# A change to a kernel

A Trainium2 kernel in Tile. Each change is traced through the code before it is run; then its result is given, and at the end why.

## The inputs

From the reference program:

~~~python
D_MODEL = 1024
BATCH = 1
SEQ = 1024
DEPTH = 1
GRID_W = 64
CTX_LEN = 256
RET_HEADS = 8
RET_QK_DIM = 64
RET_V_DIM = 128
RET_QK_WIDTH = RET_HEADS * RET_QK_DIM
RET_V_WIDTH = RET_HEADS * RET_V_DIM
CHUNK = 128
ROPE_BASE = 10000.0
FOURIER_GROUPS = 4
FOURIER_GROUP_DIM = 128
FOURIER_WIDTH = FOURIER_GROUPS * FOURIER_GROUP_DIM
Q_OFF = 0
K_OFF = Q_OFF + RET_QK_WIDTH
V_OFF = K_OFF + RET_QK_WIDTH
G_OFF = V_OFF + RET_V_WIDTH
F_OFF = G_OFF + RET_V_WIDTH
IN_COLS = F_OFF + FOURIER_WIDTH
N_BRANCHES = 2
FFN_DIM = 2816
CONV_W = 3
N_MOD = 6
EPS = 1e-6
kernel_name = "hybrid_retention_fourier_convffn_dit_block"
_drawn_inputs = setup_inputs
def setup_inputs(seed: int = 0) -> dict:
    key = jax.random.key(seed)
    ks = jax.random.split(key, 24)
    def nrm(k, shape, scale):
        return jax.random.normal(k, shape, jnp.float32) * scale
    d = D_MODEL
    base_decay = jnp.log(-jnp.log1p(-(2.0 ** (-5.0 - jnp.arange(RET_HEADS, dtype=jnp.float32)))))
    return {
        "x": nrm(ks[0], (BATCH, SEQ, d), 1.0),
        "c": nrm(ks[1], (BATCH, d), 1.0),
        "ctx": nrm(ks[2], (BATCH, CTX_LEN, d), 1.0),
        "c_ctx": nrm(ks[3], (d,), 1.0),
        "w_mod": nrm(ks[4], (DEPTH, d, N_MOD * d), 0.5 * d ** -0.5),
        "b_mod": nrm(ks[5], (DEPTH, N_MOD * d), 0.01),
        "norm1_w": 1.0 + nrm(ks[6], (DEPTH, d), 0.05),
        "w_in": nrm(ks[7], (DEPTH, d, IN_COLS), d ** -0.5),
        "ret_decay_f": base_decay[None] + nrm(ks[8], (DEPTH, RET_HEADS), 0.1),
        "ret_decay_b": base_decay[None] + nrm(ks[9], (DEPTH, RET_HEADS), 0.1),
        "w_ret_out": nrm(ks[10], (DEPTH, RET_V_WIDTH, d), RET_V_WIDTH ** -0.5),
        "w_four_out": nrm(ks[11], (DEPTH, FOURIER_WIDTH, d), FOURIER_WIDTH ** -0.5),
        "w_branch_gate": nrm(ks[12], (DEPTH, d, N_BRANCHES * d), d ** -0.5),
        "b_branch_gate": nrm(ks[13], (DEPTH, N_BRANCHES * d), 0.01),
        "w_out": nrm(ks[14], (DEPTH, d, d), d ** -0.5),
        "norm2_w": 1.0 + nrm(ks[15], (DEPTH, d), 0.05),
        "w_up": nrm(ks[16], (DEPTH, d, 2 * FFN_DIM), d ** -0.5),
        "conv_w": nrm(ks[17], (DEPTH, CONV_W, 2 * FFN_DIM), CONV_W ** -0.5),
        "conv_b": nrm(ks[18], (DEPTH, 2 * FFN_DIM), 0.01),
        "w_down": nrm(ks[19], (DEPTH, FFN_DIM, d), FFN_DIM ** -0.5),
        "final_norm_w": 1.0 + nrm(ks[20], (d,), 0.05),
    }
def setup_inputs(seed=0):
    import zlib
    import numpy as np
    out = dict(_drawn_inputs(seed))
    spreads = {}
    factors = {'b_mod': 4.894, 'norm1_w': 4.289, 'b_branch_gate': 33.104, 'norm2_w': 3.36, 'conv_b': 8.0}
    for name, (base, spread) in spreads.items():
        noise = np.random.default_rng([zlib.crc32(name.encode()), seed]).standard_normal(out[name].shape)
        drawn = base * np.exp(spread * noise) if base else spread * noise
        out[name] = __import__('jax').numpy.asarray(drawn.astype(out[name].dtype))
    for name, factor in factors.items():
        out[name] = (out[name] * factor).astype(out[name].dtype)
    return out
~~~

## The kernel

This version passes the check below.

~~~python
from contextlib import ExitStack
import concourse.bass as bass
import concourse.tile as tile
from concourse import mybir
from concourse.masks import make_identity
from concourse._compat import with_exitstack
F32 = mybir.dt.float32
F32R = mybir.dt.float32r
I32 = mybir.dt.int32
AF = mybir.ActivationFunctionType
ALU = mybir.AluOpType
PSUM = bass.MemoryType.PSUM
DRAM = bass.MemoryType.DRAM
P = 128
D = 1024
L = 1024
LC = 256
KD = D // P
NT = L // P
H = 8
QK = 64
FF = 2816
NF = FF // P
EPS = 1e-6
GRID_W = 64
T4 = 16
WPRI = 0
ONACT = (1, 1, 0)
MODS = (2, 2, 2, 2)
ONPOOL = (3,5)
SPLIT_U = ((1, 0),)
LOG2E = 1.4426950408889634
MAGIC = 12582912.0
LN2_HI = -0.693359375
LN2_LO = 2.12194440e-4
EXP_C = [1.0, 0.5, 1.0 / 6, 1.0 / 24, 1.0 / 120, 1.0 / 720, 1.0 / 5040]
@with_exitstack
def tile_block(ctx: ExitStack, tc: tile.TileContext, a: dict, out: bass.AP):
    nc = tc.nc
    V, S, T, G = nc.vector, nc.scalar, nc.tensor, nc.gpsimd
    dma = nc.sync.dma_start
    def tt(out, in0, in1, op):
        V.tensor_tensor(out=out, in0=in0, in1=in1, op=op)
    def tsc(out, in0, s1, op0, s2=None, op1=None):
        if op1 is None:
            V.tensor_scalar(out=out, in0=in0, scalar1=s1, scalar2=None, op0=op0)
        else:
            V.tensor_scalar(out=out, in0=in0, scalar1=s1, scalar2=s2, op0=op0, op1=op1)
    def stt(out, in0, s, in1, op0, op1):
        V.scalar_tensor_tensor(out=out, in0=in0, scalar=s, in1=in1, op0=op0, op1=op1)
    ADD, SUB, MUL = ALU.add, ALU.subtract, ALU.mult
    const = ctx.enter_context(tc.tile_pool(name="const", bufs=1))
    wp = ctx.enter_context(tc.tile_pool(name="wp", bufs=2))
    ap = ctx.enter_context(tc.tile_pool(name="ap", bufs=4))
    dr = ctx.enter_context(tc.tile_pool(name="dr", bufs=1, space=DRAM))
    ident = const.tile([P, P], F32, name="ident")
    make_identity(nc, ident)
    silrow = const.tile([P, D], F32, name="silrow")
    modc = const.tile([P, 4, KD], F32, name="modc")
    sel = const.tile([P, 2], F32, name="sel")
    bmodc = const.tile([P, 6, KD], F32, name="bmodc")
    norms = const.tile([P, 2, KD], F32, name="norms")
    a1 = const.tile([P, KD, 2], F32, name="a1")
    b1 = const.tile([P, KD, 2], F32, name="b1")
    a2 = const.tile([P, KD], F32, name="a2")
    b2 = modc[:, 2, :]
    bbg = const.tile([P, 16], F32, name="bbg")
    convw = const.tile([P, 2 * NF, 3], F32, name="convw")
    convb = const.tile([P, 2 * NF], F32, name="convb")
    mhalf = const.tile([P, 4], F32, name="mhalf")
    epsc = const.tile([P, 1], F32, name="epsc")
    ycx = silrow[:, :LC]
    ones = const.tile([P, 256], F32, name="ones")
    V.memset(mhalf, -0.5)
    V.memset(epsc, EPS)
    r_d = dr.tile([H, P, L], F32, name="r_d")
    sr_d = dr.tile([KD, P, L], F32, name="sr_d")
    t_d = dr.tile([KD, P, L], F32, name="t_d")
    g_d = [dr.tile([1, L], F32, name=f"g_d{i}") for i in range(2)]
    def split(hi, lo, src):
        S.copy(hi, src)
        tt(lo, src, hi.bitcast(F32), SUB)
    def wload(w, i, name, scale=None, pool=None):
        hi, lo = ((pool or wp).tile([P, 2048], F32R, tag=f"w{n}", name=f"{name}{i}{n}") for n in ("hi", "lo"))
        for s in range(2):
            raw = wp.tile([P, 1024], F32, tag="wraw", bufs=3, name=f"{name}{i}r{s}")
            dma(raw, w[i, s])
            if scale is not None:
                tt(raw, raw, scale, MUL)
            c = slice(s * 1024, s * 1024 + 1024)
            with tc.high_priority(offset=WPRI):
                split(hi[:, c], lo[:, c], raw)
        return hi, lo
    def wload_k(w, i, name, k=KD, scale=None, pool=None):
        return view(wload(w, i, name, scale, pool), "p (k n) -> p k n", k=k)
    def mm3(o, l, r, first, last):
        T.matmul(o, l[0], r[0], start=first, stop=False)
        T.matmul(o, l[0], r[1], start=False, stop=False)
        T.matmul(o, l[1], r[0], start=False, stop=last)
    def view(w, rest, **kw):
        return tuple(t.rearrange(rest, **kw) for t in w)
    def pick(w, *idx):
        return tuple(t[idx] for t in w)
    ALL = slice(None)
    def blk(i, n=P):
        return slice(i * n, i * n + n)
    pr = [ctx.enter_context(tc.tile_pool(name="pr0", bufs=2, space=PSUM))]
    kps = ctx.enter_context(ExitStack())
    kp = kps.enter_context(tc.tile_pool(name="kp", bufs=1, space=PSUM))
    rcount = [0]
    def mmt(name):
        return pm[0].tile([P, 1024], F32, tag="mm", name=name)
    pm = []
    def rt(name):
        rcount[0] += 1
        return pr[rcount[0] % len(pr)].tile([P, 512], F32, tag="r", name=name)
    def mod_cols(pool, sil, w, j):
        ps = rt(f"m1_{j}p")
        for s in range(2):
            raw = pool.tile([P, 1024], F32, tag="mraw", bufs=8, name=f"m1_{j}r{s}")
            dma(raw, w[j, s])
            for q in range(4):
                T.matmul(ps[32 * q:32 * q + 32, :256], sil[:, 4 * s + q, :], raw[:, blk(q, 256)],
                         start=(s == 0), stop=(s == 1), tile_position=(0, 32 * q))
        rows = pool.tile([P, 256], F32, tag="mrows", bufs=2, name=f"m1_{j}rows")
        S.copy(rows, ps[:, :256])
        pc = ps[:, 256:260]
        for b in range(2):
            T.matmul(pc[:, 2 * b:2 * b + 2], rows[:, blk(b)], sel, start=True, stop=True)
        tsc(a1[:, j, :], pc[:, 0:2], bmodc[:, 0, j:j + 1], ADD, 1.0, ADD)
        tsc(a1[:, j, :], a1[:, j, :], norms[:, 0, j:j + 1], MUL)
        tsc(b1[:, j, :], pc[:, 2:4], bmodc[:, 1, j:j + 1], ADD)
    def mod_dot(i):
        raw = wp.tile([P, 1024], F32, tag="wraw", bufs=3, name=f"mt{i}")
        dma(raw, a["wmT"][i])
        q, j = divmod(i, KD)
        acc = const.tile([P, 2], F32, tag="modh", bufs=2, name=f"mh{i}")
        for h in range(2):
            c = blk(h, 512)
            V.scalar_tensor_tensor(out=raw[:, c], in0=raw[:, c], scalar=1.0, in1=silrow[:, c], op0=MUL, op1=MUL,
                                   accum_out=acc[:, h:h + 1])
        stt(modc[:, q, j:j + 1], acc[:, 0:1], acc[:, 1:2], bmodc[:, 2 + q, j:j + 1], ADD, ADD)
        if j == KD - 1:
            if q == 1:
                stt(a2, modc[:, 1, :], 1.0, norms[:, 1, :], ADD, MUL)
            elif q != 2:
                ps = rt(f"gt{q}")
                T.transpose(out=ps[0:KD, 0:P], in_=modc[:, q, :], identity=ident)
                row = const.tile([KD, P], F32, tag="grow", name=f"gr{q}")
                S.copy(row, ps[0:KD, 0:P])
                dma(g_d[q // 3].rearrange("a (k p) -> (a k) p", p=P), row)
    def t2(pool, name, n=512, dt=F32, tag="t2"):
        return pool.tile([P, 512], dt, tag=tag, bufs=T2[tag], name=name)[:, :n]
    def expo(dst, x, pool, n, shift, lim):
        t1, tr, ti = (t2(pool, f"e{c}", n, dt, "t2b") for c, dt in (("k", F32), ("r", F32), ("i", I32)))
        tsc(x, x, -lim, ALU.max, 88.0, ALU.min)
        tsc(t1, x, LOG2E, MUL, MAGIC, ADD)
        tsc(t1, t1, -MAGIC, ADD)
        stt(tr, t1, LN2_HI, x, MUL, ADD)
        stt(tr, t1, LN2_LO, tr, MUL, ADD)
        tsc(ti, t1, 127.0 + shift, ADD)
        V.tensor_single_scalar(ti, ti, 23, op=ALU.logical_shift_left)
        tsc(t1, tr, EXP_C[6], MUL)
        for c in EXP_C[5::-1]:
            stt(t1, t1, c, tr, ADD, MUL)
        stt(dst, t1, 1.0, ti.bitcast(F32), ADD, MUL)
    def rstd_bc(pool, slices, n, name, y=None):
        ps = rt(f"ss{name}")
        for k in range(KD):
            sq = t2(pool, f"sq{name}{k}", n)
            q = 32 * (k % 4)
            S.activation(sq, slices[k], AF.Square)
            T.matmul(ps[q:q + 32, :n], ones[:, 0:32], sq, start=(k < 4), stop=(k >= 4), tile_position=(0, q))
        part = t2(pool, f"pt{name}", n)
        S.copy(part, ps[:, :n])
        T.matmul(ps[:, :n], ones[:, 128:256], part, start=True, stop=True)
        if y is None:
            y = pool.tile([P, 512], F32, tag="tab", bufs=3, name=f"y{name}")[:, :n]
        u, v = (t2(pool, f"{c}{name}", n) for c in "uv")
        S.activation(y, ps[:, :n], AF.Abs_reciprocal_sqrt, bias=epsc, scale=1.0 / D)
        tsc(v, ps[:, :n], 1.0 / D, MUL, EPS, ADD)
        tt(u, y, y, MUL)
        tt(u, u, v, MUL)
        tsc(u, u, -0.5, MUL, 1.5, ADD)
        tt(y, y, u, MUL)
        return y
    def h_slice(src, y, hi, lo, k, col, on_act):
        m, b = a1[:, k, col:col + 1], b1[:, k, col:col + 1]
        if on_act:
            tt(src, src, y, MUL)
            S.activation(src, src, AF.Identity, bias=b, scale=m)
            split(hi, lo, src)
        else:
            stt(src, src, m, y, MUL, MUL)
            S.activation(hi, src, AF.Identity, bias=b)
            stt(lo, src, b, hi.bitcast(F32), ADD, SUB)
    hT = [tuple(ap.tile([P, KD, 512], F32R, tag="A", name=f"h{t}{n}") for n in "hl") for t in range(2)]
    T2 = {"t2": 5}
    with tc.tile_pool(name="sp", bufs=1) as sp:
        xh = [sp.tile([P, KD, 512], F32, name=f"xh{t}") for t in range(2)]
        ccs = sp.tile([P, KD, 2], F32, name="ccs")
        sil = sp.tile([P, KD, 32], F32, name="sil")
        V.memset(sil, 0.0)
        dma(ccs, a["cc"])
        S.activation(sil[:, :, 0:2], ccs, AF.Silu)
        V.memset(ones[:, 0:128], 1.0)
        V.memset(ones[:, 128:256], 1.0 / 32)
        w0 = [None] * KD
        groups = [(0, slice(0, 256), (0, 1)), (0, slice(256, 512), (2, 3)), (1, slice(0, 512), (4, 5))]
        def load_x(g):
            t, c, _ = groups[g]
            for q in ((0, 1), (2, 3), (4, 5, 6, 7))[g]:
                nk = 4 if g < 2 else 2
                dma(xh[t][:, blk(q % (KD // nk), nk), c], a["xT"][q].rearrange("p (k n) -> p k n", k=nk))
        def x_slices(g):
            t, c, _ = groups[g]
            return [xh[t][:, k, c] for k in range(KD)]
        w0t = [tuple(wp.tile([P, 4, 512], F32R, tag=f"w{n}", name=f"w0{i}{n}") for n in ("hi", "lo")) for i in range(2)]
        def load_w0(q):
            raw = wp.tile([P, 1024], F32, tag="wraw", bufs=3, name=f"w0r{q}")
            dma(raw, a["w_qkv0"][q // 2, q % 2])
            raw = raw.rearrange("p (k n) -> p k n", k=2)
            for k in range(2):
                w0[2 * q + k] = pick(w0t[q // 2], ALL, 2 * (q % 2) + k)
            ks = slice(2 * (q % 2), 2 * (q % 2) + 2)
            split(w0t[q // 2][0][:, ks], w0t[q // 2][1][:, ks], raw)
        def k_step(k, n, ps):
            mm3(ps, pick(hT[n // 4], ALL, k, blk(n % 4)), w0[k], k == 0, k == KD - 1)
        def h_step(g, k):
            t, c, _ = groups[g]
            h_slice(xh[t][:, k, c], ys[g], hT[t][0][:, k, c], hT[t][1][:, k, c], k, 0, ONACT[g])
        def k_steps(g, k):
            for n in groups[g][2]:
                k_step(k, n, psk[n])
        def mod(k):
            if k < KD:
                mod_cols(sp, sil, a["wm1"], k)
                if k % 2 == 0:
                    load_w0(k // 2)
        def rms(g):
            c = groups[g][1]
            return rstd_bc(sp, x_slices(g), c.stop - c.start, f"x{g}")
        psk = [kp.tile([P, 512], F32, name=f"pk{n}") for n in range(6)]
        load_x(0)
        for t, n in ((bmodc, "bmodc"), (norms, "norms"), (sel, "sel")):
            dma(t, a[n])
        ys = [rms(0)]
        mod(0)
        h_step(0, 0)
        k_steps(0, 0)
        load_x(1)
        ys.append(rms(1))
        mod(1)
        h_step(1, 0)
        k_steps(1, 0)
        for g in range(2):
            h_step(g, 1)
            k_steps(g, 1)
        load_x(2)
        mod(2)
        ys.append(rms(2))
        h_step(2, 0)
        for g in range(2):
            h_step(g, 2)
            k_steps(g, 2)
        k_steps(2, 0)
        h_step(2, 1)
        mod(3)
        for k in range(1, KD):
            mod(k + 3)
            if k + 2 < KD:
                h_step(0, k + 2)
                h_step(1, k + 2)
            if k + 1 < KD:
                h_step(2, k + 1)
            if k == 4:
                cs = [sp.tile([P, 4, 256], F32, tag="mraw", bufs=8, name=f"cs{i}") for i in range(2)]
                for i in range(2):
                    dma(cs[i], a["ctxT"][:, 4 * i:4 * i + 4, :])
                rstd_bc(sp, [cs[k // 4][:, k % 4, :] for k in range(KD)], LC, "c", ycx)
            if k > 2:
                k_steps(0, k)
                k_steps(1, k)
            k_steps(2, k)
        psk += [rt(f"pk{n}") for n in (6, 7)]
        for k in range(KD):
            for n in (6, 7):
                k_step(k, n, psk[n])
        wg0 = wload_k(a["w_g"], 0, "wg")
    T2 = {"t2": 4, "t2b": 4}
    with tc.tile_pool(name="rp", bufs=1) as rp:
        def t4(name, shape=(4, 256), dt=F32):
            return rp.tile([P, *shape], dt, tag="t4", bufs=T4, name=name)
        ctt = [t4(f"ctt{i}") for i in range(2)]
        hc = [tuple(t4(f"hc{i}{n}", dt=F32R) for n in "hl") for i in range(2)]
        kcs = t4("kcs", (2, 512))
        s0_all = rp.tile([P, H, P], F32, name="s0_all")
        dec = rp.tile([P, 32], F32, name="dec")
        lg = rp.tile([P, 32], F32, name="lg")
        expc = rp.tile([P, 6], F32, name="expc")
        ropec = rp.tile([P, NT, 2, 32], F32, name="ropec")
        decm = rp.tile([P, 4, P], F32, name="decm")
        sm = rp.tile([P, 56], F32, name="sm")
        smx = rp.tile([P, 56], F32, name="smx")
        for t, n in ((ropec, "ropec"), (dec, "dec"), (expc, "expc"), (decm, "decm")):
            dma(t, a[n])
        for i in range(2):
            dma(ctt[i], a["ctxT"][:, 4 * i:4 * i + 4, :])
        def decay_tables(p):
            x = t2(rp, f"dx{p}", tag="t2b")
            tab = rp.tile([P, 4, P], F32, tag="tab", bufs=1, name=f"tab{p}")
            for i in range(2):
                h = 2 * p + i
                tsc(x[:, blk(i)], decm[:, 0, :], lg[:, h:h + 1], MUL)
                stt(x[:, blk(i)], decm[:, 1, :], lg[:, 8 + h:9 + h], x[:, blk(i)], MUL, ADD)
                tsc(x[:, blk(2 + i)], decm[:, 2 + i, :], lg[:, 24 + 2 * p + i:25 + 2 * p + i], MUL)
            expo(tab.rearrange("p a b -> p (a b)"), x, rp, 512, -3, 84.0)
            for i in range(2):
                stt(tab[:, i, :], ident, 0.125, tab[:, i, :], MUL, ADD)
            return tab
        def in_proj(wk, t, ps):
            for n in range(4):
                for k in range(KD):
                    mm3(ps[:, n, :], pick(hT[t], ALL, k, blk(n)), wk(k), k == 0, k == KD - 1)
        def rope(ps, dst, n0, nt, name):
            pv = ps.rearrange("p n (g two d) -> p n g two d", two=2, d=32)
            qv = dst.rearrange("p n (g two d) -> p n g two d", two=2, d=32)
            c = ropec[:, n0:n0 + nt, 0, :].unsqueeze(2).broadcast_to([P, nt, 4, 32])
            s = ropec[:, n0:n0 + nt, 1, :].unsqueeze(2).broadcast_to([P, nt, 4, 32])
            prod = []
            for i in range(2):
                u, w = [t2(rp, f"ro{name}{i}{j}", P * nt, tag="t2b").rearrange("p (n g d) -> p n g d", n=nt, g=4)
                        for j in range(2)]
                tt(u, pv[:, :, :, 0, :], s if i else c, MUL)
                tt(w, pv[:, :, :, 1, :], c if i else s, MUL)
                prod.append((u, w))
            for i in range(2):
                tt(qv[:, :, :, i, :], *prod[i], ADD if i else SUB)
        def ctx_proj(wk, name):
            ps = rt(name).rearrange("p (n c) -> p n c", n=2)
            for n in range(2):
                for k in range(KD):
                    mm3(ps[:, n, :], pick(hc[k // 4], ALL, k % 4, blk(n)), wk(k), k == 0, k == KD - 1)
            return ps
        def ctx_state(p, wk):
            vc = t2(rp, f"vc{p}").rearrange("p (n c) -> p n c", n=2)
            S.copy(vc, ctx_proj(wk, f"vc{p}"))
            kcfb = t2(rp, f"kcfb{p}").rearrange("p (j h f d) -> p j h f d", j=2, h=2, f=2)
            for j in range(2):
                for f in range(2):
                    c = 16 + 16 * j + 8 * f + 2 * p
                    tt(kcfb[:, j, :, f, :], kcs[:, j, blk(p)].rearrange("p (h d) -> p h d", h=2),
                       sm[:, c:c + 2].unsqueeze(2).broadcast_to([P, 2, QK]), MUL)
            ps = rt(f"s0{p}")
            for i in range(2):
                for j in range(2):
                    T.matmul(ps[:, blk(i)], kcfb[:, j, i].rearrange("p a b -> p (a b)"), vc[:, j, blk(i)],
                             start=(j == 0), stop=(j == 1))
            S.copy(s0_all[:, 2 * p:2 * p + 2, :], ps[:, :256].rearrange("p (h e) -> p h e", h=2))
        def retention(p, qkr, vt, tab, sg):
            kfb = [t4(f"kfb{p}{i}", (NT, P)) for i in range(2)]
            qT = t4(f"qT{p}", (L,))
            kT = t4(f"kT{p}", (L,))
            for i in range(2):
                for t in range(2):
                    for f in range(2):
                        S.mul(kfb[i][:, 4 * t:4 * t + 4, blk(f, QK)], qkr[t][:, :, P + QK * i:P + QK * i + QK],
                              sm[:, 8 * f + 2 * p + i:8 * f + 2 * p + i + 1])
            for i, dst in ((1, kT), (0, qT)):
                for t in range(2):
                    ps = rt(f"tr{p}{t}{i}")
                    for n in range(4):
                        T.transpose(out=ps[:, blk(n)], in_=qkr[t][:, n, blk(i)], identity=ident)
                    S.copy(dst[:, blk(t, 512)], ps)
            qfb, ss = [], []
            for i in range(2):
                h = 2 * p + i
                hp = blk(i, QK)
                qfb.append(t4(f"qfb{h}", (L,)))
                ss.append(t4(f"ss{h}", (NT, P)))
                s = ss[i]
                S.copy(s[0:64, 0, :], s0_all[0:64, h, :])
                S.copy(s[64:128, NT - 1, :], s0_all[64:128, h, :])
                kv = [rt(f"kv{h}{t}") for t in range(2)]
                for n in range(NT):
                    T.matmul(kv[n // 4][:, blk(n % 4)], kfb[i][:, n, :], vt[n // 4][:, n % 4, blk(i)],
                             start=True, stop=True)
                for n in range(NT - 1):
                    stt(s[0:64, n + 1, :], s[0:64, n, :], sm[0:64, 48 + h:49 + h],
                        kv[n // 4][0:64, blk(n % 4)], MUL, ADD)
                    m = NT - 1 - n
                    stt(s[64:128, m - 1, :], s[64:128, m, :], sm[64:128, 48 + h:49 + h],
                        kv[m // 4][64:128, blk(m % 4)], MUL, ADD)
                for f in range(2):
                    tt(qfb[i][blk(f, QK), :].rearrange("p (n c) -> p n c", n=NT),
                       qT[hp, :].rearrange("p (n c) -> p n c", n=NT),
                       tab[hp, 2 + f, :].unsqueeze(1).broadcast_to([QK, NT, P]), MUL)
            for i in range(2):
                for t in range(2):
                    h = 2 * p + i
                    hp = blk(i, QK)
                    sc = rt(f"sc{h}{t}")
                    for n in range(4):
                        c = blk(4 * t + n)
                        T.matmul(sc[:, blk(n)], kT[hp, c], qT[hp, c], start=True, stop=True)
                    pt = t2(rp, f"pt{h}{t}").rearrange("p (n c) -> p n c", n=4)
                    tt(pt, sc.rearrange("p (n c) -> p n c", n=4),
                       tab[:, i, :].unsqueeze(1).broadcast_to([P, 4, P]), MUL)
                    o = rt(f"o{h}{t}")
                    for n in range(4):
                        T.matmul(o[:, blk(n)], pt[:, n, :], vt[t][:, n, blk(i)], start=True, stop=False)
                        T.matmul(o[:, blk(n)], qfb[i][:, blk(4 * t + n)], ss[i][:, 4 * t + n, :],
                                 start=False, stop=True)
                    st = rp.tile([P, 4, 6], F32, tag="st", bufs=2, name=f"st{h}{t}")
                    mv = rp.tile([P, 4, 2], F32, tag="mv", bufs=2, name=f"mv{h}{t}")
                    rs = rp.tile([P, 4], F32, tag="rst", bufs=2, name=f"rst{h}{t}")
                    nm = rp.tile([P, 4], F32, tag="nm", bufs=2, name=f"nm{h}{t}")
                    for n in range(4):
                        V.bn_stats(st[:, n, :], o[:, blk(n)])
                        V.bn_aggr(mv[:, n, :], st[:, n, :])
                    tsc(rs, mv[:, :, 1], EPS, ADD)
                    G.tensor_tensor(out=rs, in0=rs, in1=mhalf, op=ALU.pow)
                    stt(nm, mv[:, :, 0], -1.0, rs, MUL, MUL)
                    on = t2(rp, f"on{h}{t}").rearrange("p (n c) -> p n c", n=4)
                    for n in range(4):
                        S.activation(on[:, n, :], o[:, blk(n)], AF.Identity, bias=nm[:, n:n + 1],
                                     scale=rs[:, n:n + 1])
                    ot = rt(f"ot{h}{t}")
                    for n in range(4):
                        T.transpose(out=ot[:, blk(n)], in_=on[:, n, :], identity=ident)
                    ro = t2(rp, f"rr{h}{t}")
                    tt(ro, ot, sg[i][:, blk(t, 512)], MUL)
                    dma(r_d[h][:, blk(t, 512)], ro)
        def gate_proj(p, w):
            sg = []
            for i in range(2):
                ps = mmt(f"g{p}{i}")
                for t in range(2):
                    for k in range(KD):
                        mm3(ps[:, blk(t, 512)], pick(w, ALL, k, blk(i)), pick(hT[t], ALL, k), k == 0, k == KD - 1)
                sg.append(t4(f"sg{p}{i}", (L,)))
                S.activation(sg[i], ps, AF.Silu)
            return sg
        def qkv_tiles(p):
            return [t4(f"qkr{p}{t}") for t in range(2)], [t4(f"v{p}{t}") for t in range(2)]
        qkr, vt = qkv_tiles(0)
        for n in range(NT):
            ps = psk[n].rearrange("p (n c) -> p n c", n=1)
            t, c = n // 4, slice(n % 4, n % 4 + 1)
            S.copy(qkr[t][:, c, :], ps[:, :, 0:256])
            S.copy(vt[t][:, c, :], ps[:, :, 256:512])
            if n % 4 == 3:
                rope(qkr[t], qkr[t], 4 * t, 4, f"0{t}")
        kps.close()
        pm.append(ctx.enter_context(tc.tile_pool(name="pm", bufs=2, space=PSUM)))
        pr.append(ctx.enter_context(tc.tile_pool(name="pr1", bufs=2, space=PSUM)))
        cs = [ctt[k // 4][:, k % 4, :] for k in range(KD)]
        for k in range(KD):
            h_slice(cs[k], ycx, hc[k // 4][0][:, k % 4, :], hc[k // 4][1][:, k % 4, :], k, 1, True)
        expo(lg, dec, rp, 32, 0, 87.0)
        tsc(lg, lg, -1.0, MUL)
        for f in range(2):
            tsc(smx[:, blk(f, 8)], lg[:, blk(f, 8)], expc[:, f:f + 1], MUL)
            for i in range(2):
                tsc(smx[:, 16 + 16 * i + 8 * f:24 + 16 * i + 8 * f], lg[:, blk(f, 8)],
                    expc[:, 2 + 2 * i + f:3 + 2 * i + f], MUL)
        tsc(smx[:, 48:56], lg[:, 16:24], float(P), MUL)
        expo(sm, smx, rp, 56, 0, 87.0)
        tab = decay_tables(0)
        sg = gate_proj(0, wg0)
        for i in range(2):
            w = wload_k(a["w_kc"], i, "wkc")
            S.copy(kcs[:, :, blk(i, 256)], ctx_proj(lambda k: pick(w, ALL, k), f"kc{i}"))
        for p in range(4):
            w = wload_k(a["w_v"], p, "wvc")
            ctx_state(p, lambda k: pick(w, ALL, k))
        dma(silrow, a["crow"].partition_broadcast(P))
        S.activation(silrow, silrow, AF.Silu)
        mods = list(range(4 * KD))
        def run_mods(n):
            for _ in range(min(n, len(mods))):
                mod_dot(mods.pop(0))
        retention(0, qkr, vt, tab, sg)
        for p in range(1, 4):
            qkr, vt = qkv_tiles(p)
            w = wload_k(a["w_qk"], p - 1, "wqk")
            for t in range(2):
                ps = mmt(f"qk{p}{t}").rearrange("p (n c) -> p n c", n=4)
                in_proj(lambda k: pick(w, ALL, k), t, ps)
                S.copy(qkr[t], ps)
                rope(qkr[t], qkr[t], 4 * t, 4, f"{p}{t}")
            w = wload_k(a["w_v"], p, "wv")
            for t in range(2):
                ps = mmt(f"v{p}{t}").rearrange("p (n c) -> p n c", n=4)
                in_proj(lambda k: pick(w, ALL, k), t, ps)
                S.copy(vt[t], ps)
            tab = decay_tables(p)
            run_mods(MODS[0])
            sg = gate_proj(p, wload_k(a["w_g"], p, "wg"))
            run_mods(MODS[1])
            retention(p, qkr, vt, tab, sg)
        for t, n in ((bbg, "bbg"), (convw, "convw"), (convb, "convb")):
            dma(t, a[n])
        def gate(w, js, cs, ss, name):
            pss = [mmt(f"{name}{c}") for c in cs]
            for t in range(2):
                for j, ps in zip(js, pss):
                    for k in range(KD):
                        mm3(ps[:, blk(t, 512)], pick(w, ALL, k, blk(j)), pick(hT[t], ALL, k), k == 0, k == KD - 1)
            for c, ps, s in zip(cs, pss, ss):
                S.activation(s, ps, AF.Sigmoid, bias=bbg[:, c:c + 1])
        for i in range(4):
            w = wload_k(a["w_bg"], i, "wbr")
            for j in range(2):
                s = t4(f"sr{2 * i + j}", (L,))
                gate(w, (j,), (2 * i + j,), (s,), "gr")
                dma(sr_d[2 * i + j], s)
                run_mods(MODS[2])
    with tc.tile_pool(name="zp", bufs=1) as zp, tc.tile_pool(name="fp", bufs=1) as fp:
        z = tuple(zp.tile([P, 4, L], F32R, name=f"z{n}") for n in "hl")
        fourc = zp.tile([P, 2304], F32, name="fourc")
        cdft = zp.tile([P, 256], F32, name="cdft")
        dma(fourc, a["fourc"])
        dma(cdft, a["cdft"])
        def fourier(g, ps):
            f = fp.tile([P, L], F32, tag="f", name=f"f{g}")
            S.copy(f, ps)
            eo = fp.tile([P, L], F32, tag="eo", name=f"eo{g}")
            e, o = eo[:, :512], eo[:, 512:]
            tt(e, f[:, :512], f[:, 512:], ADD)
            tt(o, f[:, :512], f[:, 512:], SUB)
            F = fp.tile([P, L], F32, tag="F", name=f"F{g}")
            for op, c in ((SUB, 1), (ADD, 256)):
                tt(F[:, c:c + 255], o[:, 1:256], o[:, 511:256:-1], op)
            S.copy(F[:, 0:1], o[:, 0:1])
            S.copy(F[:, 511:512], o[:, 256:257])
            tt(F[:, 768:1024], e[:, 0:256], e[:, 256:512], ADD)
            d = f[:, 0:256]
            tt(d, e[:, 0:256], e[:, 256:512], SUB)
            for op, c in ((SUB, 513), (ADD, 640)):
                tt(F[:, c:c + 127], d[:, 1:128], d[:, 255:128:-1], op)
            S.copy(F[:, 512:513], d[:, 0:1])
            S.copy(F[:, 767:768], d[:, 128:129])
            X = fp.tile([P, 10, P], F32, tag="X", name=f"X{g}")
            C, SN = cdft[:, 0:128], cdft[:, 128:256]
            for lo, blocks in ((0, [(0, C), (1, C), (2, SN), (3, SN)]), (4, [(4, C), (5, SN)]),
                               (6, [(6, cdft), (7, cdft)])):
                pc = rt(f"X{g}{lo}")
                c = 0
                for b, m in blocks:
                    n = m.shape[1]
                    T.matmul(pc[:, c:c + n], F[:, blk(b)], m, start=True, stop=True)
                    c += n
                V.tensor_copy(X[:, lo:lo + c // P, :], pc[:, :c].rearrange("p (b n) -> p b n", n=P))
            po, pe = rt(f"zo{g}"), rt(f"ze{g}")
            for i in range(2):
                T.matmul(po[:, 0:256], X[:, i, :], fourc[:, blk(i, 256)], start=(i == 0), stop=(i == 1))
            for i in range(2):
                T.matmul(po[:, 256:512], X[:, 2 + i, :], fourc[:, blk(2 + i, 256)], start=(i == 0), stop=(i == 1))
            T.matmul(pe[:, 0:128], X[:, 4, :], fourc[:, 1024:1152], start=True, stop=True)
            T.matmul(pe[:, 128:256], X[:, 5, :], fourc[:, 1152:1280], start=True, stop=True)
            for i in range(4):
                T.matmul(pe[:, 256:512], X[:, 6 + i, :], fourc[:, 1280 + 256 * i:1536 + 256 * i],
                         start=(i == 0), stop=(i == 3))
            q = fp.tile([P, 384], F32, tag="q", bufs=1, name=f"q{g}")
            S.copy(q[:, 0:256], po[:, 256:512])
            S.copy(q[:, 256:384], pe[:, 128:256])
            zf = fp.tile([P, L], F32, tag="zf", bufs=1, name=f"zf{g}")
            tt(zf[:, 1:512:2], po[:, 0:256], q[:, 0:256], SUB)
            tt(zf[:, 1023:512:-2], po[:, 0:256], q[:, 0:256], ADD)
            tt(zf[:, 2:511:4], pe[:, 0:128], q[:, 256:384], SUB)
            tt(zf[:, 1022:513:-4], pe[:, 0:128], q[:, 256:384], ADD)
            S.copy(zf[:, 0:1024:4], pe[:, 256:512])
            split(z[0][:, g, :], z[1][:, g, :], zf)
        for i in range(2):
            w = wload_k(a["w_f"], i, "wf")
            for j in range(2):
                ps = mmt(f"f{i}{j}")
                for t in range(2):
                    for k in range(KD):
                        mm3(ps[:, blk(t, 512)], pick(w, ALL, k, blk(j)), pick(hT[t], ALL, k), k == 0, k == KD - 1)
                fourier(2 * i + j, ps)
        wfo = None
        for i in range(4):
            w = wload_k(a["w_bg"], 4 + i, "wbf")
            if i % 2 == 0:
                wfo = wload_k(a["w_four"], i // 2, "wfo", 4, pool=zp)
            ss = [fp.tile([P, L], F32, tag="s", bufs=2, name=f"s{2 * i + j}") for j in range(2)]
            if i == 3:
                gate(w, (0, 1), (14, 15), ss, "gf")
            for j in range(2):
                m = 2 * i + j
                if i < 3:
                    gate(w, (j,), (8 + m,), (ss[j],), "gf")
                ps = mmt(f"fo{m}")
                for t in range(2):
                    for k in range(4):
                        mm3(ps[:, blk(t, 512)], pick(wfo, ALL, k, blk(m % 4)), pick(z, ALL, k, blk(t, 512)),
                            k == 0, k == 3)
                tt(ss[j], ss[j], ps, MUL)
                dma(t_d[m], ss[j])
                run_mods(MODS[3])
    def load_r(t):
        r = tuple(ap.tile([P, KD, 512], F32R, tag="A", name=f"r{t}{n}") for n in "hl")
        for q in range(4):
            raw = wp.tile([P, 1024], F32, tag="wraw", bufs=3, name=f"rraw{t}{q}")
            raw = raw.rearrange("p (h n) -> p h n", h=2)
            hs = slice(2 * q, 2 * q + 2)
            dma(raw, r_d[hs, :, blk(t, 512)].rearrange("h p n -> p h n"))
            split(r[0][:, hs, :], r[1][:, hs, :], raw)
        return r
    cp = ctx.enter_context(tc.tile_pool(name="cp", bufs=1))
    acc = [cp.tile([P, 4, L], F32, name=f"acc{t}") for t in range(2)]
    h2 = []
    def sum_sq(junk, src, ss, i):
        S.activation(junk, src, AF.Square, accum_out=ss[:, i:i + 1])
    def rms_rstd(ss):
        tt(ss[:, 0:1], ss[:, 0:1], ss[:, 1:2], ADD)
        tsc(ss[:, 0:1], ss[:, 0:1], 1.0 / D, MUL, EPS, ADD)
        G.tensor_tensor(out=ss[:, 0:1], in0=ss[:, 0:1], in1=mhalf[:, 0:1], op=ALU.pow)
        return ss[:, 0:1]
    def ssq(name):
        return const.tile([P, 2], F32, tag="ssq", bufs=8, name=f"ssq{name}")
    with tc.tile_pool(name="mp", bufs=2) as mp, tc.tile_pool(name="bp", bufs=2) as bp:
        g1 = mp.tile([P, L], F32, tag="g1", bufs=1, name="g1")
        dma(g1, g_d[0].partition_broadcast(P))
        r = load_r(0)
        for t in range(2):
            y = tuple((ap if t == 0 else bp).tile([P, KD, 512], F32R, tag="A" if t == 0 else "B", name=f"y{t}{n}")
                      for n in "hl")
            for i in range(4):
                w = wload_k(a["w_ret"], i, f"wr{t}")
                sr = mp.tile([P, 2, 512], F32, tag="xn", bufs=4, name=f"sr{t}{i}")
                tf = mp.tile([P, 2, 512], F32, tag="xn", bufs=4, name=f"tf{t}{i}")
                ms = slice(2 * i, 2 * i + 2)
                dma(sr, sr_d[ms, :, blk(t, 512)].rearrange("m p n -> p m n"))
                dma(tf, t_d[ms, :, blk(t, 512)].rearrange("m p n -> p m n"))
                ps = mmt(f"re{t}{i}").rearrange("p (m n) -> p m n", m=2)
                for j in range(2):
                    for k in range(KD):
                        mm3(ps[:, j, :], pick(w, ALL, k, blk(j)), pick(r, ALL, k), k == 0, k == KD - 1)
                for j in (slice(0, 2),) if i < 3 else (slice(0, 1), slice(1, 2)):
                    tt(sr[:, j], sr[:, j], ps[:, j], MUL)
                    tt(sr[:, j], sr[:, j], tf[:, j], ADD)
                    ys = slice(2 * i + j.start, 2 * i + j.stop)
                    split(y[0][:, ys, :], y[1][:, ys, :], sr[:, j])
            for n in range(4):
                dma(acc[t][:, n, :], a["xn"][4 * t + n])
            for i in range(4):
                w = wload_k(a["w_out"], i, f"wo{t}")
                if t == 0 and i == 2:
                    r = load_r(1)
                ps = mmt(f"wo{t}{i}").rearrange("p (n c) -> p n c", n=4) if i < 3 else None
                gb = g1[:, blk(i, 256)].unsqueeze(1)
                for n in range(4):
                    pn = ps[:, n, :] if i < 3 else rt(f"wo{t}{i}{n}")[:, :256]
                    for k in range(KD):
                        mm3(pn, pick(y, ALL, k, blk(n)), pick(w, ALL, k), k == 0, k == KD - 1)
                    if i == 3:
                        d = acc[t][:, n, blk(i, 256)]
                        tmp = mp.tile([P, L], F32, tag="xn", bufs=4, name=f"xt{t}{i}{n}")[:, :256]
                        tt(tmp, pn, g1[:, blk(i, 256)], MUL)
                        tt(d, d, tmp, ADD)
                        sum_sq(pn, d, sqs[n], 1)
                if i < 3:
                    tmp = mp.tile([P, 4, 256], F32, tag="xn", bufs=4, name=f"xt{t}{i}")
                    d = acc[t][:, :, blk(i, 256)]
                    tt(tmp, ps, gb.broadcast_to([P, 4, 256]), MUL)
                    tt(d, d, tmp, ADD)
                if i == 2:
                    sqs = [ssq(f"b{t}{n}") for n in range(4)]
                    junk = mp.tile([P, L], F32, tag="xn", bufs=4, name=f"junk{t}")
                    for n in range(4):
                        sum_sq(junk[:, 0:768], acc[t][:, n, 0:768], sqs[n], 0)
            h2.append(tuple(ap.tile([P, KD, 512], F32R, tag="A", name=f"h2{t}{n}") for n in "hl"))
            dg = mp.tile([P, 4, P], F32, tag="dg", bufs=1, name=f"dg{t}")
            for n in range(4):
                tsc(dg[:, n, :], ident, rms_rstd(sqs[n]), MUL)
            ps = rt(f"rb{t}")
            T.matmul(ps, ones[:, 0:128], dg.rearrange("p n c -> p (n c)"), start=True, stop=True)
            rb = mp.tile([P, 512], F32, tag="rb", bufs=1, name=f"rb{t}")
            S.copy(rb, ps)
            for k in range(KD):
                ps = rt(f"tr{t}{k}")
                for n in range(4):
                    T.transpose(out=ps[:, blk(n)], in_=acc[t][:, n, blk(k)], identity=ident)
                hf = mp.tile([P, 512], F32, tag="rraw", bufs=2, name=f"h2f{t}{k}")
                hi, lo = h2[t][0][:, k, :], h2[t][1][:, k, :]
                stt(hf, ps, a2[:, k:k + 1], rb, MUL, MUL)
                S.activation(hi, hf, AF.Identity, bias=b2[:, k:k + 1])
                stt(lo, hf, b2[:, k:k + 1], hi.bitcast(F32), ADD, SUB)
    with tc.tile_pool(name="ff", bufs=2) as ff:
        g2 = ff.tile([P, L], F32, tag="g2", bufs=1, name="g2")
        fnw = ff.tile([P, L], F32, tag="fnw", bufs=1, name="fnw")
        dma(g2, g_d[1].partition_broadcast(P))
        dma(fnw, a["fnw"].partition_broadcast(P))
        pts = []
        def down(q):
            last = q == NF // 2 - 1
            w = wload_k(a["w_down"], q, "wd", 2, scale=g2)
            for n in range(NT):
                src = acc[n // 4][:, n % 4, :]
                ss = ssq(f"f{n}") if last else None
                for c in range(2):
                    ps = rt(f"d{q}{n}{c}")
                    for k in range(2):
                        mm3(ps, pick(pts[q], ALL, k, blk(n)), pick(w, ALL, k, blk(c, 512)), k == 0, k == 1)
                    d = src[:, blk(c, 512)]
                    tt(d, d, ps, ADD)
                    if last:
                        sum_sq(ps, d, ss, c)
                if last:
                    rs = rms_rstd(ss)
                    ot = ff.tile([P, L], F32, tag="t", bufs=5, name=f"out{n}")
                    for c in ((0, 1024),) if n < NT - 2 else ((0, 512), (512, 1024)):
                        c = slice(*c)
                        if n in ONPOOL:
                            S.mul(ot[:, c], src[:, c], rs)
                            G.tensor_tensor(out=ot[:, c], in0=ot[:, c], in1=fnw[:, c], op=MUL)
                        else:
                            stt(ot[:, c], src[:, c], rs, fnw[:, c], MUL, MUL)
                        dma(out[blk(n), c], ot[:, c])
        for i in range(NF):
            w = wload_k(a["w_up"], i, "wu")
            u = []
            for j in range(2):
                c = i + NF * j
                if (i, j) in SPLIT_U:
                    halves = [rt(f"u{i}{j}{t}") for t in range(2)]
                    pss = [(halves[t], 512 * t, 512) for t in range(2)]
                else:
                    ps = mmt(f"u{i}{j}")
                    halves = [ps[:, blk(t, 512)] for t in range(2)]
                    pss = [(ps, 0, L)]
                for t in range(2):
                    for k in range(KD):
                        mm3(halves[t], pick(w, ALL, k, blk(j)), pick(h2[t], ALL, k), k == 0, k == KD - 1)
                tl = ff.tile([P, L], F32, tag="t", bufs=5, name=f"t{i}{j}")
                for ps, o, n in pss:
                    S.activation(tl[:, o:o + n], ps, AF.Identity, bias=convb[:, c:c + 1], scale=convw[:, c, 1:2])
                for ps, o, n in pss:
                    e = min(o + n, L - 1)
                    stt(tl[:, o + 1:e + 1], ps[:, 0:e - o], convw[:, c, 0:1], tl[:, o + 1:e + 1], MUL, ADD)
                    b = max(o - 1, 0)
                    stt(tl[:, b:o + n - 1], ps[:, b + 1 - o:n], convw[:, c, 2:3], tl[:, b:o + n - 1], MUL, ADD)
                u.append(tl)
            S.activation(u[0], u[0], AF.Gelu_apprx_tanh)
            tt(u[0], u[0], u[1], MUL)
            if i % 2 == 0:
                pt = tuple(ff.tile([P, 2, L], F32R, tag=f"p{n}", name=f"p{i}{n}") for n in "hl")
            split(pt[0][:, i % 2, :], pt[1][:, i % 2, :], u[0])
            if i % 2 == 1:
                pts.append(pt)
                if i > 1:
                    down(i // 2 - 1)
        down(NF // 2 - 1)
def _layouts(x, c, ctx, c_ctx, w_mod, b_mod, norm1_w, w_in, ret_decay_f, ret_decay_b, w_ret_out, w_four_out,
             w_branch_gate, b_branch_gate, w_out, norm2_w, w_up, conv_w, conv_b, w_down, final_norm_w):
    import numpy as np
    f32 = np.float32
    C = np.ascontiguousarray
    def cols(w, idx):
        kt = w.shape[0] // P
        s = w[:, idx].reshape(kt, P, len(idx)).transpose(1, 0, 2).reshape(P, 2, -1)
        return s.transpose(1, 0, 2)
    def chunks(w, groups):
        return C(np.stack([cols(w, g) for g in groups]))
    def rng(a, n):
        return np.arange(a, a + n)
    o = {}
    xs, cx = x[0], ctx[0]
    xT = xs.T.reshape(KD, P, 2, 512).transpose(2, 1, 0, 3)
    x0 = xT[0].reshape(P, 2, 4, 2, 256).transpose(3, 1, 0, 2, 4).reshape(4, P, 1024)
    x1 = xT[1].reshape(P, 4, 1024).transpose(1, 0, 2)
    o["xT"] = C(np.concatenate([x0, x1]))
    o["xn"] = C(xs.reshape(NT, P, D))
    o["ctxT"] = C(cx.T.reshape(KD, P, LC).transpose(1, 0, 2))
    o["cc"] = C(np.stack([c[0], c_ctx], -1).reshape(KD, P, 2).transpose(1, 0, 2))
    wm, bm = w_mod[0], b_mod[0]
    pair = lambda i0, i1: [np.concatenate([rng(i0 * D + P * j, P), rng(i1 * D + P * j, P)]) for j in range(KD)]
    o["wm1"] = chunks(wm, pair(1, 0))
    o["wmT"] = C(wm.reshape(D, 6, KD, P)[:, [2, 4, 3, 5]].transpose(1, 2, 3, 0).reshape(4 * KD, P, D))
    o["crow"] = C(c[0:1])
    bs = bm.reshape(6, KD, P)
    o["bmodc"] = C(bs[[1, 0, 2, 4, 3, 5]].transpose(2, 0, 1))
    o["norms"] = C(np.stack([norm1_w[0], norm2_w[0]]).reshape(2, KD, P).transpose(2, 0, 1))
    o["fnw"] = C(final_norm_w[None])
    wi = w_in[0]
    ko, vo, go, fo = 512, 1024, 2048, 3072
    qk = [np.concatenate([rng(P * p, P), rng(ko + P * p, P)]) for p in range(4)]
    qkv0 = np.concatenate([qk[0], rng(vo, 256)])
    o["w_qkv0"] = C(np.stack([cols(wi[512 * i:512 * i + 512], qkv0) for i in range(2)]))
    o["w_qk"] = chunks(wi, qk[1:])
    o["w_v"] = chunks(wi, [rng(vo + 256 * p, 256) for p in range(4)])
    o["w_g"] = chunks(wi, [rng(go + 256 * p, 256) for p in range(4)])
    o["w_f"] = chunks(wi, [rng(fo + 256 * i, 256) for i in range(2)])
    o["w_kc"] = chunks(wi, [rng(ko + 256 * i, 256) for i in range(2)])
    o["w_bg"] = chunks(w_branch_gate[0], [rng(256 * i, 256) for i in range(8)])
    o["bbg"] = C(b_branch_gate[0].reshape(16, P).T)
    o["w_ret"] = chunks(w_ret_out[0], [rng(256 * i, 256) for i in range(4)])
    o["w_four"] = chunks(w_four_out[0], [rng(512 * i, 512) for i in range(2)])
    o["w_out"] = chunks(w_out[0], [rng(256 * i, 256) for i in range(4)])
    o["w_up"] = chunks(w_up[0], [np.concatenate([rng(P * i, P), rng(FF + P * i, P)]) for i in range(NF)])
    o["w_down"] = C(w_down[0].reshape(NF // 2, 2, P, D))
    o["convw"] = C(conv_w[0].T.reshape(2 * NF, P, 3).transpose(1, 0, 2))
    o["convb"] = C(conv_b[0].reshape(2 * NF, P).T)
    df, db = ret_decay_f[0], ret_decay_b[0]
    dec = np.empty((P, 32), f32)
    dec[:, 0:8], dec[:, 8:16] = df, db
    dec[:64, 16:24], dec[64:, 16:24] = df, db
    for h in range(H):
        r = slice(64 * (h % 2), 64 * (h % 2) + 64)
        dec[r, 24 + 2 * (h // 2)], dec[r, 25 + 2 * (h // 2)] = df[h], db[h]
    o["dec"] = dec
    s = np.arange(P)
    l = np.arange(LC).reshape(2, P)
    o["expc"] = C(np.stack([127 - s, s, 255 - l[0], l[0], 255 - l[1], l[1]], -1).astype(f32))
    d = s[None, :] - s[:, None]
    one = np.ones((P, 1))
    o["decm"] = C(np.stack([np.maximum(d, 0), np.maximum(-d, 0), one * (s + 1), one * (128 - s)], 1).astype(f32))
    t = np.arange(L)
    inv = (f32(10000.0) ** (-np.arange(16, dtype=f32) / f32(16))).astype(f32)
    ang = np.concatenate([(t // GRID_W).astype(f32)[:, None] * inv, (t % GRID_W).astype(f32)[:, None] * inv], 1)
    cs = np.stack([np.cos(ang), np.sin(ang)], 1).astype(f32)
    o["ropec"] = C(cs.reshape(NT, P, 2, 32).transpose(1, 0, 2, 3))
    def dft(ll, kk, n, fn):
        return fn(2 * np.pi * ((ll[:, None] * kk[None, :]) % n) / n)
    sc = 1.0 / np.sqrt(1024.0 * 128.0)
    j, m = 2 * np.arange(256) + 1, 2 * np.arange(128) + 1
    l0, q = np.arange(256), np.arange(256)
    sp = lambda w: [w[:128], w[128:]]
    four = sp(dft(l0, j, 1024, np.cos)) + sp(dft(l0 + 1, j, 1024, np.sin)) \
        + [dft(s, m, 512, np.cos), dft(s + 1, m, 512, np.sin)] \
        + [w for u, v in zip(sp(dft(l0, q, 256, np.cos)), sp(-dft(l0, q, 256, np.sin))) for w in (u, v)]
    o["fourc"] = C((np.concatenate(four, 1) * sc).astype(f32))
    o["cdft"] = C(np.concatenate([dft(s, s, 128, np.cos), dft(s, s, 128, np.sin)], 1).astype(f32))
    sel = np.zeros((P, 2), f32)
    sel[0::32, 0] = 1
    sel[1::32, 1] = 1
    o["sel"] = sel
    return o
def kernel(**inputs):
    import numpy as np
    import concourse.bacc as bacc
    from concourse.bass_utils import run_bass_kernel_spmd
    arrays = _layouts(**{k: np.asarray(v) for k, v in inputs.items()})
    nc = bacc.Bacc("TRN2", target_bir_lowering=False, num_devices=1)
    aps = {n: nc.dram_tensor(n, v.shape, mybir.dt.from_np(v.dtype), kind="ExternalInput").ap()
           for n, v in arrays.items()}
    out = nc.dram_tensor("out", (L, D), F32, kind="ExternalOutput").ap()
    with tile.TileContext(nc, schedule_with_timeline_sim=True) as tc:
        tile_block(tc, aps, out)
    r = run_bass_kernel_spmd(nc, [arrays], core_ids=[0])
    return r.results[0]["out"].reshape(1, L, D)
~~~

## The check

Each version is built for the chip and then run in the instruction-level simulator with its race detector on. The run must end, and the outputs must be finite and agree with the reference within bounds. A version can fail by a data race, a semaphore race, a deadlock, NaN or inf, wrong values, a read of memory that it has not written, or a refusal by the build. The simulator fills memory that was never written with NaN and refuses most reads of bytes that still belong to an earlier tile. Tile gives a tile its slot at its first write; tiles of one tag take their slots in the order in which the code first writes them, while other ready work may be reordered; a deadlock over slots is found when the kernel is built.

## Change 1, to the kernel above

~~~diff
--- before.py
+++ after.py
@@ -23,7 +23,7 @@
 NF = FF // P
 EPS = 1e-6
 GRID_W = 64
-T4 = 16
+T4 = 17
 WPRI = 0
 ONACT = (1, 1, 0)
 MODS = (2, 2, 2, 2)
@@ -287,7 +287,7 @@
             for n in (6, 7):
                 k_step(k, n, psk[n])
         wg0 = wload_k(a["w_g"], 0, "wg")
-    T2 = {"t2": 4, "t2b": 4}
+    T2 = {"t2": 4, "t2b": 2}
     with tc.tile_pool(name="rp", bufs=1) as rp:
         def t4(name, shape=(4, 256), dt=F32):
             return rp.tile([P, *shape], dt, tag="t4", bufs=T4, name=name)
~~~

### Trace

1. The diff, hunk by hunk.
 - `T4 = 16` becomes `T4 = 17`: one more slot for tag "t4" in pool `rp`, each slot [P, 1024] F32, 4096 bytes per partition.
 - `T2 = {"t2": 4, "t2b": 4}` becomes `{"t2": 4, "t2b": 2}`: tag "t2b" in `rp` falls from four slots to two, each [P, 512] four-byte elements, 2048 bytes per partition. The users are `rope`, `expo` and `x` in `decay_tables`. No PSUM bank, shape, index or written semaphore changes.

2. Space. Does `rp` still fit? Tag "t4" grows by 17*4096 - 16*4096 = 4096 bytes. Tag "t2b" shrinks by 2*2048 = 4096 bytes. The net is 0 bytes per partition, and both tags live in the same pool, so the peak of that phase is unchanged. This suspicion closes.

3. Tag "t4". Every `t4(...)` passes `bufs=T4`, so all of them agree on 17. An extra slot can only delay reuse. The tiles keep their first-write order and their sizes (`NT*P` = `L` = 4*256 = 2*512 = 1024 elements). No cycle can come from this hunk.

4. Which "t2b" user comes first? `t2` reads `bufs=T2[tag]` when called. In the `sp` phase T2 holds only "t2", and neither `rstd_bc` nor anything else there asks for "t2b". The first user in `rp` is `rope(qkr[t], qkr[t], 4 * t, 4, f"0{t}")`, called at n = 3 and n = 7.

5. `rope` by hand, t = 0, nt = 4, n = P * nt = 512. Each call to `t2(rp, f"ro{name}{i}{j}", ..., tag="t2b")` gives a separate tile: u0, w0, u1, w1.
 - i = 0: `tt(u, pv[:, :, :, 0, :], s if i else c, MUL)` writes u0 and takes slot 0. `tt(w, pv[:, :, :, 1, :], c if i else s, MUL)` writes w0 and takes slot 1.
 - i = 1: the same line writes u1, which is the third "t2b" tile. With two slots it needs u0 or w0 to be released.
 The only reader of u0 and w0 is the later `tt(qv[:, :, :, i, :], *prod[i], ADD if i else SUB)` at i = 0. Could the scheduler pull that reader ahead, since its inputs u0 and w0 are ready?

6. Testing that question: in the call, `ps` and `dst` are both `qkr[t]`, so `pv` and `qv` are views of the same bytes. The i = 0 combine writes `qv[:, :, :, 0, :]`, which is what u1's multiply reads as `pv[:, :, :, 0, :]`. In the code's order that read comes first, so the combine carries a write-after-read dependence on u1's multiply. The chain closes:
 - u1's multiply waits for the slot of u0 or w0;
 - that release waits for the i = 0 combine;
 - the combine waits for u1's multiply to read.
 Moving the combine forward would break the dependence, and first writes of one tag keep code order, so w1 cannot go around u1 either. Nothing else frees a slot, since u0 and w0 are the first tiles of the tag. The cycle exists on every schedule.

7. The next user, `expo(lg, dec, rp, 32, 0, 87.0)`. Here x is `dec`, outside the tag, so three tiles are asked for: t1, tr and ti. First writes: `tsc(t1, x, LOG2E, ...)`, `stt(tr, t1, LN2_HI, ...)`, `tsc(ti, t1, 127.0 + shift, ADD)`. At ti both slots are held. t1 and tr are still used by the polynomial, and t1's last use is `stt(dst, t1, 1.0, ti.bitcast(F32), ADD, MUL)`, which needs ti. tr's last use is the `for c in EXP_C[5::-1]` loop, which operates in place on t1. The loop rewrites t1 after ti's read of it, so it too must follow the ti write. That is a second cycle.

8. `decay_tables` holds `x` in "t2b" while calling `expo`: x, t1, tr, ti make four tiles. `stt(tr, t1, LN2_HI, x, ...)` needs x and t1 both live along with a slot for tr, so the third tile already blocks. A third cycle, later than the others.

9. Could another fault be met earlier? No bytes are read without a writer, since the operands are unchanged. No new instruction is added, so no engine or dtype rule is touched. The allocation does not grow. A slot deadlock is found when the kernel is built, before any value is computed.

10. Weighing: the extra "t4" slot is harmless and the space total is exactly balanced. The two "t2b" slots are fewer than the four products that in-place `rope` must hold and the three temporaries of `expo`. The `rope` cycle in step 6 is certain and first, with `expo` behind it. The forecast is a deadlock over slots, reported at build.

Verdict before the run: it deadlocks (chance of passing: 1 in 100).

### Result

The version deadlocked.

~~~text
DeadlockException: Deadlock detected!
Tile ro0010_795 (needed by I-797, InstTensorTensor from kernel.py::43) is waiting for a slot of tag 't2b' of pool 'rp' (bufs=2); all of that tag's slots are held by ro0000_791, ro0001_792.
Tile vc3_1379 (needed by I-1380, InstMatmult from kernel.py::97) is waiting for a slot of tag 'r' of pool 'pr1' (bufs=2); all of that tag's slots are held by vc1_1235, vc2_1307.
Tile v10_1954 (needed by I-1955, InstMatmult from kernel.py::97) is waiting for a slot of tag 'mm' of pool 'pm' (bufs=2); all of that tag's slots are held by qk10_1728, qk11_1836.
Tile wg1hi_2190 (needed by I-2194, InstTensorCopy from kernel.py::81) is waiting for a slot of tag 'whi' of pool 'wp' (bufs=2); all of that tag's slots are held by wv1hi_1944, wvc3hi_1368.
Tile wqk1r1_2596 (needed by I-2597, InstDMACopy from kernel.py::87) is waiting for a slot of tag 'wraw' of pool 'wp' (bufs=3); all of that tag's slots are held by wg1r0_2192, wg1r1_2196, wqk1r0_2592.
If the tiles on a line above must be live at the same time, raise bufs= for their tag or give some of them another tag.
  line 851, in kernel: with tile.TileContext(nc, schedule_with_timeline_sim=True) as tc:
~~~

## Trying a fix

Step 6 found it: `ro0010_795` is u1, and `ro0000_791`, `ro0001_792`, u0 and w0, hold both slots at `bufs=2`. Steps 7 and 8 name the same slip. Because `T4 = 17` spends those bytes, `rope`, `expo` and `decay_tables` must each live within two "t2b" tiles.

~~~diff
--- before.py
+++ after.py
@@ -153,5 +153,6 @@
         return pool.tile([P, 512], dt, tag=tag, bufs=T2[tag], name=name)[:, :n]
     def expo(dst, x, pool, n, shift, lim):
-        t1, tr, ti = (t2(pool, f"e{c}", n, dt, "t2b") for c, dt in (("k", F32), ("r", F32), ("i", I32)))
+        t1, tr = (t2(pool, f"e{c}", n, tag="t2b") for c in "kr")
+        ti = x[:, :n].bitcast(I32)
         tsc(x, x, -lim, ALU.max, 88.0, ALU.min)
         tsc(t1, x, LOG2E, MUL, MAGIC, ADD)
@@ -308,6 +309,6 @@
             dma(ctt[i], a["ctxT"][:, 4 * i:4 * i + 4, :])
         def decay_tables(p):
-            x = t2(rp, f"dx{p}", tag="t2b")
             tab = rp.tile([P, 4, P], F32, tag="tab", bufs=1, name=f"tab{p}")
+            x = tab.rearrange("p a b -> p (a b)")
             for i in range(2):
                 h = 2 * p + i
@@ -315,5 +316,5 @@
                 stt(x[:, blk(i)], decm[:, 1, :], lg[:, 8 + h:9 + h], x[:, blk(i)], MUL, ADD)
                 tsc(x[:, blk(2 + i)], decm[:, 2 + i, :], lg[:, 24 + 2 * p + i:25 + 2 * p + i], MUL)
-            expo(tab.rearrange("p a b -> p (a b)"), x, rp, 512, -3, 84.0)
+            expo(x, x, rp, 512, -3, 84.0)
             for i in range(2):
                 stt(tab[:, i, :], ident, 0.125, tab[:, i, :], MUL, ADD)
@@ -328,13 +329,12 @@
             c = ropec[:, n0:n0 + nt, 0, :].unsqueeze(2).broadcast_to([P, nt, 4, 32])
             s = ropec[:, n0:n0 + nt, 1, :].unsqueeze(2).broadcast_to([P, nt, 4, 32])
-            prod = []
-            for i in range(2):
-                u, w = [t2(rp, f"ro{name}{i}{j}", P * nt, tag="t2b").rearrange("p (n g d) -> p n g d", n=nt, g=4)
-                        for j in range(2)]
-                tt(u, pv[:, :, :, 0, :], s if i else c, MUL)
-                tt(w, pv[:, :, :, 1, :], c if i else s, MUL)
-                prod.append((u, w))
-            for i in range(2):
-                tt(qv[:, :, :, i, :], *prod[i], ADD if i else SUB)
+            u, w = [t2(rp, f"ro{name}{j}", P * nt, tag="t2b").rearrange("p (n g d) -> p n g d", n=nt, g=4)
+                    for j in range(2)]
+            tt(u, pv[:, :, :, 0, :], s, MUL)
+            tt(w, pv[:, :, :, 1, :], s, MUL)
+            for i in range(2):
+                tt(qv[:, :, :, i, :], pv[:, :, :, i, :], c, MUL)
+            tt(qv[:, :, :, 0, :], qv[:, :, :, 0, :], w, SUB)
+            tt(qv[:, :, :, 1, :], qv[:, :, :, 1, :], u, ADD)
         def ctx_proj(wk, name):
             ps = rt(name).rearrange("p (n c) -> p n c", n=2)
~~~

`rope` saves both sine products before scaling in place, so it holds two tiles. `expo` holds `t1` and `tr`; `ti` reuses `x` after its last read. `decay_tables` builds `x` inside `tab`, whose one slot frees after the preceding `retention`. Each sum keeps its terms, and `dec` and `smx` are not read again. Space stays balanced at zero. The remaining risks are the integer view of `x` as an output and a slot cycle hidden behind the first. Chance of passing: 90 in 100.

The patched version passed the check.

The run confirms that the three patched "t2b" users build and pass together with 17 "t4" and two "t2b" slots; no hunk was tested alone, and the version was not run on a chip. The patch cures the fault and keeps the whole change. It gives up building `x` before the preceding `retention` releases `tab`. "must each live within two" is too strong: a third slot paid for from another tag would break step 6's cycle.

## Why change 1 failed

A slot is released only after its tile's last use, and an in-place write must follow every earlier read of the bytes it overwrites. The first rule is Tile's; the second binds here because `pv` and `qv` are views of one tile. Before the change, four slots let `rope` write all its products before any combine had to run.

On a chip. The build stops while the instructions are being ordered, so no program exists and nothing reaches a chip.

On a chip. The build stops while the instructions are being ordered, so no program exists and nothing reaches a chip.

The trace in hindsight. The forecast was right, and by the true cause: step 6 decided it. Step 10 overstates the need: "the four products that in-place `rope` must hold". Three slots would let that code's first combine run, because it waits for the third product's read and the fourth product reads the other half. The cycles of steps 7 and 8 follow from the code but were not run apart; the message names only a `rope` tile for this tag. The message leaves the space sum of step 2 open; the patched version keeps the same slot counts and builds, so the phase fits.

To carry over. When a tag's `bufs` is cut, find the instruction whose completion releases a slot, and check whether any dependence, such as one from an in-place view, keeps it behind the first write of the tile that waits for that slot.
